# A change to a kernel

A Trainium2 kernel in raw Bass. Each change is traced through the code before it is run; then its result is given, and at the end why.

## The inputs

From the reference program:

~~~python
D_MODEL = 1024
BATCH = 1
SEQ = 512
DEPTH = 2
N_A_LAYERS = DEPTH // 2
N_B_LAYERS = DEPTH - N_A_LAYERS
HEAD_DIM = 64
RWKV_HEADS = D_MODEL // HEAD_DIM
D_DECAY_LORA = max(32, int(round(1.8 * D_MODEL ** 0.5 / 32)) * 32)
D_AAA_LORA = max(32, int(round(1.8 * D_MODEL ** 0.5 / 32)) * 32)
D_MV_LORA = max(32, int(round(1.3 * D_MODEL ** 0.5 / 32)) * 32)
D_GATE_LORA = max(32, int(round(0.6 * D_MODEL ** 0.8 / 32)) * 32)
GN_EPS = 64e-5
N_Q_HEADS = D_MODEL // HEAD_DIM
N_KV_HEADS = 2
GROUP = N_Q_HEADS // N_KV_HEADS
WINDOW = 128
BLOCK = WINDOW
FFN_DIM = 4 * D_MODEL
RMS_EPS = 1e-6
DEPTH_2 = 1
CTX_LEN = 256
GRID_W = 64
RET_W = D_MODEL // 2
RET_HEADS = 4
RET_HEAD_DIM = RET_W // RET_HEADS
FOURIER_W = D_MODEL - RET_W
FOURIER_GROUPS = 4
FOURIER_GROUP_DIM = FOURIER_W // FOURIER_GROUPS
MIX_W = RET_W + FOURIER_W
IN_W = 4 * RET_W + FOURIER_W
D_FF = ((8 * D_MODEL // 3 + 127) // 128) * 128
CONV_WIDTH = 3
CHUNK = 128
ROPE_BASE = 10000.0
NORM_EPS = 1e-6
def setup_inputs(seed=0):
    out = dict(first_inputs(seed))
    for name, value in second_inputs(seed + 1).items():
        if name != "x":
            out[name + "_2"] = value
    return out
def setup_inputs(seed=0):
    import zlib
    import numpy as np
    out = dict(_drawn_inputs(seed))
    spreads = {}
    factors = {'a_w1': 8.0,
     'a_w2': 8.0,
     'a_gn_g': 5.183,
     'a_gn_b': 4.317,
     'kv_norm': 8.0,
     'k_gain': 8.0,
     'b_q_gain': 8.0,
     'b_sinks': 96.64,
     'b_ada_2': 2.683,
     'g_mix_pre_2': 2.745,
     'g_mix_post_2': 17.422,
     'g_ffn_pre_2': 3.058,
     'g_ffn_post_2': 17.031,
     'conv_b_2': 25.625}
    for name, (base, spread) in spreads.items():
        noise = np.random.default_rng([zlib.crc32(name.encode()), seed]).standard_normal(out[name].shape)
        drawn = base * np.exp(spread * noise) if base else spread * noise
        out[name] = __import__('jax').numpy.asarray(drawn.astype(out[name].dtype))
    for name, factor in factors.items():
        out[name] = (out[name] * factor).astype(out[name].dtype)
    return out
~~~

## The kernel

This version passes the check below. Parts that the changes do not touch are left out, as marked.

~~~python
import math
from contextlib import ExitStack, contextmanager
import numpy as np
import concourse.bass as bass
from concourse import mybir
F32 = mybir.dt.float32
F32R = mybir.dt.float32r
ALU = mybir.AluOpType
ACT = mybir.ActivationFunctionType
AX = mybir.AxisListType
P = 128
C = 1024
CB = C // P
T = 512
TB = T // P
HEADS = 16
HD = 64
# ... lines 18 to 20 left out
CTX = 256
# ... lines 22 to 28 left out
HC = 64
NCH = T // HC
COLS = {}
def _columns():
    at = 0
    for name, n in (
        ("ln_mix0", 8), ("ln_mix1", 8), ("ln_mlp0", 8), ("ln_mlp1", 8), ("mu", 48), ("a0", 8),
# ... lines 36 to 42 stand in the diff
    return at
N_COLS = _columns()
# ... lines 45 to 47 left out
def constants():
# ... lines 49 to 64 left out
    for cb in range(CB):
        sel[i, cb, 2 * cb + i // 64] = 1.0
    selt = np.zeros((P, CB * P), np.float32)
    selt[:HEADS] = sel.transpose(2, 1, 0).reshape(HEADS, CB * P)
    seg, col = np.arange(2 * (HC + 1))[None, :] // (HC + 1), np.arange(2 * (HC + 1))[None, :] % (HC + 1)
    tri = (t // HC == seg) * ((t % HC < col) * 1.0 - (t % HC < HC // 2))
# ... lines 71 to 77 stand in the diff
    pos = np.arange(T, dtype=np.float64)
    n_freq = P // 4
    freqs = 10000.0 ** (-np.arange(n_freq, dtype=np.float32) / n_freq)
# ... lines 81 to 98 left out
        self.sem, self.name, self.book, self.n = sem, name, book, 0
        self.first, self.marks = 0, None
    def step(self, *marks):
        self.n += 1
        for m in marks:
            self.book[self.name, m] = self.n
            if self.marks is not None:
                self.marks.append(m)
        return 1
    def at(self, what, loop=None, ago=0):
        v = what if isinstance(what, int) else self.book[self.name, what] if "built" in self.book else self.book.get((self.name, what), 1)
        if loop is None:
            return v
        per = self.book.get((self.name, "per turn", loop.name), 1)
        return loop.i * per + (v - ago * per if (self.name, what) in self.book or isinstance(what, int) else 1)
    def begin(self):
        self.first, self.marks = self.n, []
# ... lines 116 to 128 left out
def program(nc, t, out, book):
    ctx = ExitStack()
    with ctx:
        KB = 1024
        base = 16640
        def at(name, kb, shape, dt=F32):
            return nc.alloc_sbuf_tensor_at(name, [P] + list(shape), dt, offset=base + int(kb * KB))
        slab = ctx.enter_context(nc.sbuf_tensor("slab", [P, (229368 - base) // 4 - 8], F32))
        vec = at("vec", 0, [N_COLS])
        sqs = at("sqs", 2, [N_SQ * P])
        sel = at("sel", 10, [CB, HEADS])
# ... lines 140 to 145 stand in the diff
        wlo = [at(f"wlo{s}", 48 + 4 * s, [1024], F32R) for s in range(SLOTS)]
        A0 = 64
        def sq(name):
            return sqs[:, SQ_AT[name] * P:(SQ_AT[name] + 1) * P]
        def col(name, j=0):
            return vec[:, COLS[name] + j:COLS[name] + j + 1]
        PB = [ctx.enter_context(nc.psum_tensor(f"bank{i}", [P, 512], F32)) for i in range(8)]
        def sem(name):
            return ctx.enter_context(nc.semaphore(name))
        STEP = {}
# ... lines 156 to 166 left out
        def turns(eng, owner, name, n, units):
            mine = [s for s in STEP.values() if s.owner == owner]
            for s in mine:
                s.begin()
            with eng.Fori(0, n) as i:
                yield Loop(name, i, units)
            for s in mine:
                s.end(name, n, units)
        w_raw = [sem(f"w_raw{s}") for s in range(SLOTS)]
        w_hi, w_lo = sem("w_hi"), sem("w_lo")
        phase = sem("phase")
        in_c, in_k, in_v, in_tri = sem("in_c"), sem("in_k"), sem("in_v"), sem("in_tri")
        in_ctx, rc_out, rc_in = sem("in_ctx"), sem("rc_out"), sem("rc_in")
# ... lines 180 to 183 left out
        def phase_done(who):
            phases[who] += 1
            return 4 * phases[who]
        def turn(v, loop):
            return v if loop is None else loop.i * loop.units + v
        lin, x_sum = STEP["pe_lin"], STEP["dve_mlp"]
        def used(u, loop):
            if loop is not None and u < loop.first:
                return lin.at(("used", u + loop.units), loop, ago=1)
            return lin.at(("used", u), loop)
# ... lines 194 to 198 left out
        def x_done(stage, m):
            key = ("x", stage, m)
            return x_sum.at(("last", key) if ("dve_mlp", ("last", key)) in book else key)
        kdup, in_a, in_t = sem("kdup"), sem("in_a"), sem("in_t")
        in_mod = [sem(f"in_mod{i}") for i in range(4)]
        UR, UWO, UM0 = 0, 24, 32
        UKV = UM0 + 64
        UQ = UKV + 4
        UBO = UQ + 8
        UM1 = UBO + 8
        UCTX = UM1 + 64
        UIN = UCTX + 8
# ... lines 211 to 258 left out
        inh, inl = lambda8("inh", 64, F32R), lambda8("inl", 80, F32R)
        TG = [at(f"TG{p}", 96 + 2 * p, [T]) for p in range(2)]
        TV = [at(f"TV{p}", 100 + 2 * p, [T]) for p in range(2)]
        G2, X = lambda8("G2", 160), lambda8("X", 176)
        hidh, hidl = lambda8("hidh", 96, F32R), lambda8("hidl", 112, F32R)
# ... lines 264 to 271 left out
        QF = lambda8("QF", 144)
        BAND = at("BAND", 160, [3, 2 * P])
        S1 = [at(f"S1_{i}", 128 + 2 * i, [T]) for i in range(3)]
# ... lines 275 to 284 left out
        CX = at("CX", 144, [CB, CTX])
        chh, chl = at("chh", 128, [CB, CTX], F32R), at("chl", 136, [CB, CTX], F32R)
        RC = at("RC", 152, [CTX])
        CT = [at(f"CT{i}", 153 + i, [CTX]) for i in range(2)]
# ... lines 289 to 313 left out
        CWT = [at(f"CWT{i}", 200 + 0.125 * i, [4, 2, 2]) for i in range(2)]
# ... lines 315 to 366 left out
        rsp = nc.dram_tensor("rc_spill", (P, CTX), F32).ap()
# ... lines 368 to 372 left out
        def _(sp):
# ... lines 374 to 418 left out
                    sp.wait_ge(dmo.sem, dmo.at(("sum", tag, k - 4), lp))
# ... lines 420 to 422 left out
                    sp.wait_ge(dmo.sem, turn_before(dmo, lambda g: ("sum", g, k + 4), tag, lp))
                sp.dma_start(ADW[k % 4][:], t["w_ada_2"][k * P:(k + 1) * P, bass.ds(n * AC, AC)]).then_inc(in_mod[k % 4], 16)
            def load_turn(layer, u0, tag, n, lp):
                for j in range(8):
                    load(u0 + j, t["mlp_w1"][layer, j * P:(j + 1) * P, bass.ds(n * 1024, 1024)], loop=lp)
                    if layer == 1 and j >= 2:
                        load_modulation(j - 2, tag, n, lp)
                for j in range(8):
# ... lines 431 to 443 stand in the diff
                     dst=lambda r: r[:, 0:512].rearrange("p (a n) -> p a n", a=2))
            sp.dma_start(CPOS[:], t["k_cpos"]).then_inc(in_a, 16)
            sp.dma_start(BAND[:], t["k_band"]).then_inc(in_c, 16)
            for j in range(8):
                load(UQ + j, rows(t["b_wq"], j))
# ... lines 449 to 458 stand in the diff
                load(UIN + j, rows(t["w_in_2"], j))
            sp.wait_ge(lin.sem, lin.at(("used", UCTX + 7)))
            for dst, name in ((COS[:], "k_cos"), (SIN[:], "k_sin"), (RAMP[:], "k_ramp"), (AFT[:], "k_after"), (BEF[:], "k_before"),
# ... lines 462 to 465 left out
            for j in range(4):
                load(UIN + 16 + j, t["w_in_2"][2 * j * P:(2 * j + 2) * P, 2048:2560].rearrange("(a p) n -> p a n", p=P),
                     dst=lambda r: r[:].rearrange("p (a n) -> p a n", a=2))
# ... lines 469 to 484 left out
        def _(act):
# ... lines 486 to 497 left out
                        act.wait_ge(pn.sem, pn.at(("sum", name, kb - 2)))
                    act.activation(SQT[kb % 2][:, :n], xb(kb), ACT.Square).then_inc(an.sem, an.step(("sq", name, kb)))
                act.wait_ge(pn.sem, pn.at(("sum", name, CB - 1)))
                act.activation(RS[:, :n], PB[0][:, :n], ACT.Sqrt, scale=1.0 / C, bias=small[:, 0:1]).then_inc(an.sem, an.step(("root", name)))
            act.wait_ge(STEP["dve_norm"].sem, STEP["dve_norm"].at("eps"))
# ... lines 503 to 508 left out
                    act.wait_ge(STEP["dve_norm"].sem, STEP["dve_norm"].at(("h", kb)))
                else:
                    act.wait_ge(pl.sem, pl.at(("used", n - CB)))
# ... lines 512 to 522 left out
                    act.wait_ge(dm.sem, dm.at(("lo", v - NR)))
# ... lines 524 to 528 left out
                act.activation(xmh[v % NR][:], XM[v % NR][:], ACT.Copy).then_inc(am.sem, am.step(("hi", v)))
# ... lines 530 to 561 left out
                    act.wait_ge(lin.sem, lin.at(("bank", v // 8, m)))
                    act.activation((K_, R, V)[p][:, 4 * half + m, :], PB[m][:], ACT.Copy).then_inc(aprep.sem, aprep.step(("taken", v // 8, m)))
            def squares(cb):
                act.wait_ge(aprep.sem, aprep.at(("taken", cb // 4, cb % 4)))
# ... lines 566 to 640 left out
            act.activation(KNI[0:HEADS, :], PB[4][0:HEADS, :], ACT.Sqrt, scale=1.0 / HD, bias=small[0:HEADS, 1:2]).then_inc(ag.sem, ag.step("root"))
            for cb in range(CB):
                act.wait_ge(STEP["pool_gn"].sem, STEP["pool_gn"].at(("o", cb)))
                act.activation(inh[:, cb, :], TV[cb % 2][:], ACT.Copy).then_inc(ag.sem, ag.step(("hi", cb)))
            act.drain().then_inc(phase, 1)
            act.wait_ge(phase, phase_done("act"))
            amlp, akv, aat = STEP["act_mlp"], STEP["act_kv"], STEP["act_att"]
            dmlp = STEP["dve_mlp"]
            def split_run(u0, n, loop=None):
                for u in range(u0, u0 + n):
                    split_hi(u + 3, loop)
            def gained_hi(name, dst, gain, kb):
                act.activation(dst[:, kb, :], X[:, kb, :], ACT.Copy, scale=col(gain, kb)).then_inc(an.sem, an.step(("hi", name, kb)))
            def square_of(name, kb, block_):
                if kb >= 4:
                    act.wait_ge(pn.sem, pn.at(("sum", name, kb - 4)))
                act.activation(SQ4[kb % 4][:], block_, ACT.Square).then_inc(an.sem, an.step(("sq", name, kb)))
            def root_of(name, bank):
                act.wait_ge(pn.sem, pn.at(("sum", name, CB - 1)))
# ... lines 660 to 694 stand in the diff
            for kb in range(3):
                gained_hi("q", hidh, "ln_mix1", kb)
            split_run(UKV + 1, 3)
# ... lines 698 to 721 left out
            pa, da = STEP["pe_att"], STEP["dve_att"]
            NT = 32
            for i in range(NT + 5):
                if i < NT:
                    act.wait_ge(da.sem, da.at(("nm", i)))
                    st = small[:, 2 + 16 * (i % 4):]
# ... lines 728 to 734 stand in the diff
                    act.wait_ge(pa.sem, pa.at(("tr", k)))
# ... lines 736 to 738 left out
                if i >= 4 and (i - 4) % 2 == 1 and i - 4 < NT:
                    k = i - 4
                    pr_ = k // 2
                    cb, nn = divmod(pr_, 2)
# ... lines 743 to 747 left out
            dad, drt, dff = (STEP["dve_" + n] for n in ("ada", "ret", "ffn"))
# ... lines 749 to 752 left out
            act.activation(LT[1][:, 0:8], LT[1][:, 0:8], ACT.Exp, scale=-1.0).then_inc(aad.sem, aad.step("eabs"))
            split_run(UBO, 8)
# ... lines 755 to 765 stand in the diff
                        ready(kb)
                    if kb >= 2:
                        act.wait_ge(pn.sem, pn.at(("sum", name, kb - 2)))
# ... lines 769 to 776 stand in the diff
                if kb == 3:
                    split_run(UCTX, 1)
            split_run(UCTX + 1, 3)
# ... lines 780 to 789 left out
                act.wait_ge(lin.sem, lin.at(("bank", "ctx", 2 * tb + 1)))
# ... lines 791 to 793 left out
                act.activation(VC[tb][:], PB[2 * tb + 1][:], ACT.Copy).then_inc(art.sem, art.step(("kv", tb)))
# ... lines 795 to 802 left out
                act.wait_ge(lin.sem, lin.at(("bank", "g", m)))
# ... lines 804 to 816 left out
                act.activation(inh[:, 4 + g, :], PB[2 + g % 2][:], ACT.Copy).then_inc(af.sem, af.step(("hi", g)))
# ... lines 818 to 833 left out
                    act.wait_ge(prt.sem, prt.at(("sum", h - 1)))
                act.activation(TQ[0][:], PB[4 + h % 2][:], ACT.Square).then_inc(art.sem, art.step(("sq", h)))
                if h >= 2:
                    act.wait_ge(drt.sem, drt.at(("lo", h - 2)))
                act.activation(RET[h % 2][:], PB[4 + h % 2][:], ACT.Copy).then_inc(art.sem, art.step(("o", h)))
                act.wait_ge(prt.sem, prt.at(("sum", h)))
                if h >= 1:
                    act.wait_ge(drt.sem, drt.at(("n", h - 1)))
                act.activation(RR[:], PB[6][:], ACT.Sqrt, scale=1.0 / P, bias=small[:, 0:1]).then_inc(art.sem, art.step(("root", h)))
                act.wait_ge(drt.sem, drt.at(("ret", h)))
                act.activation(inh[:, h, :], RET[h % 2][:], ACT.Copy).then_inc(art.sem, art.step(("hi", h)))
# ... lines 845 to 862 left out
                        act.wait_ge(lin.sem, lin.at(("bank", name, q, 2 * j + hf), loop))
# ... lines 864 to 877 left out
        def _(dve):
# ... lines 879 to 884 left out
                dve.wait_ge(an.sem, an.at(("root", name)))
# ... lines 886 to 921 left out
                dve.tensor_tensor(xml[v % NR][:], XM[v % NR][:], xmh[v % NR][:].bitcast(F32), ALU.subtract).then_inc(dm.sem, dm.step(("lo", v)))
# ... lines 923 to 932 left out
                dve.wait_ge(aprep.sem, aprep.at(("taken", cb // 4, cb % 4)))
# ... lines 934 to 954 left out
                dve.wait_ge(aprep.sem, aprep.at(("taken", 2 + cb // 4, cb % 4)))
# ... lines 956 to 1051 left out
            dve.wait_ge(ag.sem, ag.at("root"))
# ... lines 1053 to 1055 left out
                dve.wait_ge(ag.sem, ag.at(("hi", cb)))
                dve.tensor_tensor(inl[:, cb, :], TV[cb % 2][:], inh[:, cb, :].bitcast(F32), ALU.subtract).then_inc(dg.sem, dg.step(("lo", cb)))
# ... lines 1058 to 1061 left out
                    dve.wait_ge(dg.sem, dg.at(("lo", cb - 2)))
# ... lines 1063 to 1073 left out
            dve.drain().then_inc(phase, 1)
            dve.wait_ge(phase, phase_done("dve"))
# ... lines 1076 to 1094 stand in the diff
                    nm = name + tag
                    def hidden_lo(m):
                        dve.wait_ge(amlp.sem, amlp.at(("hh", nm, m), lp))
                        dve.wait_ge(STEP["pool_mlp"].sem, STEP["pool_mlp"].at(("hs", nm, m), lp))
                        dve.tensor_tensor(hidl[:, m, :], HS[m % 4][:], hidh[:, m, :].bitcast(F32), ALU.subtract).then_inc(dmlp.sem, dmlp.step(("hl", nm, m)))
                    def modulation_sum(k):
                        past = {"a": 0, "b": 32, "c": 96}[tag] + 16 * (k // 4 + 1)
                        dve.wait_ge(in_mod[k % 4], past if lp is None else lp.i * 32 + past)
                        for v in range(2):
                            w, c_, acc = ADW[k % 4][:, 0:AX_ if v else AC], LT[0][:, 8 * v + k:8 * v + k + 1], ADS[v][:]
                            if k == 0:
                                dve.tensor_scalar(acc, w, c_, None, ALU.mult).then_inc(dmo.sem, dmo.step(("sum", tag, v, k), ("sum", tag, k)))
                            else:
# ... lines 1108 to 1114 stand in the diff
                        dve.wait_ge(lin.sem, lin.at(("bank", nm + "up", m), lp))
                        if m >= 4:
                            dve.wait_ge(amlp.sem, amlp.at(("hh", nm, m - 4), lp))
                            dve.wait_ge(STEP["pool_mlp"].sem, STEP["pool_mlp"].at(("hs", nm, m - 4), lp))
                        dve.scalar_tensor_tensor(HR[m % 4][:], PB[m][:], 0.0, RS[:], ALU.max, ALU.mult).then_inc(dmlp.sem, dmlp.step(("r", nm, m)))
                        if layer == 1 and m == 3:
                            dve.wait_ge(pad.sem, pad.at(("columns", tag), lp))
                            cols = PB[0][:, 0:24].rearrange("p (a b) -> p a b", b=2)
                            to = lambda n, at0: slice(at0 + n * {"a": 0, "c": 3}[tag], at0 + n * {"a": 0, "c": 3}[tag] + n) if lp is None else bass.ds(lp.i * n + n + at0, n)
                            dve.tensor_copy(adac[:, to(4, 0), :], cols[:, 0:4, :]).then_inc(dmo.sem, dmo.step())
                            dve.tensor_copy(adac[:, to(8, 16), 0:1], cols[:, 4:12, 0:1]).then_inc(dmo.sem, dmo.step(("columns", tag)))
                        if m >= 2:
# ... lines 1127 to 1149 stand in the diff
            split_run(UKV + 1, 3)
            dve.wait_ge(dn.sem, k)
            dve.wait_ge(lin.sem, lin.at(("bank", "kv", 0)))
            dve.tensor_tensor(KF[:], PB[1][:], RS[:], ALU.mult).then_inc(dk.sem, dk.step("kf"))
            dve.wait_ge(lin.sem, lin.at(("bank", "kv", 1)))
# ... lines 1155 to 1162 left out
            for m in range(CB):
                dve.wait_ge(lin.sem, lin.at(("bank", "q", m)))
# ... lines 1165 to 1173 stand in the diff
            pa = STEP["pe_att"]
            NT = 32
            for i in range(NT + 5):
                if i < NT:
                    h, nn = 2 * (i // 4) + i % 2, (i // 2) % 2
                    st = small[:, 2 + 16 * (i % 4):]
# ... lines 1180 to 1196 stand in the diff
                    dve.wait_ge(aat.sem, aat.at(("exp", k)))
                    dve.tensor_tensor(st[:, 6:8], st[:, 2:4], st[:, 4:6], ALU.add).then_inc(da.sem, da.step())
# ... lines 1199 to 1203 left out
                    for b in range(2):
                        pb = S1[k % 3][:, b * 256:(b + 1) * 256]
# ... lines 1206 to 1249 left out
            for tb in range(2):
                for d in range(2):
# ... lines 1252 to 1258 stand in the diff
                dve.tensor_tensor(adac[:, 0:16, :], adac[:, 0:16, :], b_ada[:, 0:16].unsqueeze(2).to_broadcast([P, 16, 2]), ALU.add).then_inc(dmo.sem, dmo.step())
                dve.tensor_tensor(adac[:, 16:48, 0], adac[:, 16:48, 0], b_ada[:, 16:48], ALU.add).then_inc(dmo.sem, dmo.step("mod"))
# ... lines 1261 to 1272 left out
                dve.wait_ge(dmlp.sem, dmlp.at(("hl", "mlp1c", CB - 1)))
# ... lines 1274 to 1278 left out
                    dve.wait_ge(aad.sem, aad.at(("hi", name, kb)))
                    dve.scalar_tensor_tensor(dst_l[:, kb, :n], tmp[kb % 2][:, :n], shift(kb), dst_h[:, kb, :n].bitcast(F32), ALU.add, ALU.subtract).then_inc(dad.sem, dad.step(("lo", name, kb)))
                for kb in range(CB):
                    if kb >= 2:
                        dve.wait_ge(dad.sem, dad.at(("lo", name, kb - 2)))
# ... lines 1284 to 1298 left out
                dve.wait_ge(lin.sem, lin.at(("bank", "qk", m)))
# ... lines 1300 to 1414 left out
            dve.wait_ge(fill, 48)
            add_normed(FO, GFP, X2, dff, "out")
# ... lines 1417 to 1424 stand in the diff
            def total(name, bank):
                pe.wait_ge(STEP["act_norm"].sem, STEP["act_norm"].at(("part", name)))
                pe.matmul(bank[:], sq("ones"), PART[name][:], start=True, stop=True).then_inc(pn.sem, pn.step(("total", name)))
# ... lines 1428 to 1662 left out
            for cb in range(CB):
                if cb >= 2:
                    pe.wait_ge(STEP["dve_gn"].sem, STEP["dve_gn"].at(("t2", cb - 2)))
                pe.matmul(PB[5 + cb % 2][:], selt[0:HEADS, chunk(cb)], KNI[0:HEADS, :], start=True, stop=True).then_inc(pg.sem, pg.step(("bc1", cb)))
                pe.matmul(PB[cb % 2][:], selt[:, chunk(cb)], RKS[:], start=True, stop=True).then_inc(pg.sem, pg.step(("bc2", cb)))
# ... lines 1668 to 1674 stand in the diff
                    if k == 0 and m == 0 and zero is not None:
                        pe.wait_ge(zero[0].sem, zero[0].at(zero[1], loop))
                    product(PB[m][:], u0 + k, chunk(m), mh[:, k, :], ml[:, k, :], k == 0, k == CB - 1).then_inc(
                        lin.sem, lin.step(("bank", stage, m), ("used", u0 + k)))
                for k in range(CB):
                    if ready is not None:
# ... lines 1681 to 1695 stand in the diff
            dmo = STEP["dve_mod"]
            def mlp(layer, u0, name, prev):
                def rooted():
                    pe.wait_ge(STEP["act_norm"].sem, STEP["act_norm"].at(("root", name)))
                def work(tag, u, lp):
# ... lines 1701 to 1707 stand in the diff
                    if layer == 1:
                        pe.wait_ge(dmlp.sem, dmlp.at(("r", nm, 0), lp))
                        pe.wait_ge(dmo.sem, dmo.at(("sum", tag, CB - 1), lp))
                        for b in range(AC // P):
                            for v in range(2 if b < AX_ // P else 1):
                                mm = pe.matmul(PB[0][:, 2 * b + v:2 * b + v + 1], ADS[v][:, chunk(b)], sq("ones")[:, 0:1], start=True, stop=True)
                        mm.then_inc(pad.sem, pad.step(("columns", tag)))
                        wide(u + 8, hidh, hidl, nm, lp, ready=(dmlp, ("hl", nm)), free=evicted, zero=(dmo, ("columns", tag)))
# ... lines 1716 to 1743 stand in the diff
                pe.wait_ge(dk.sem, dk.at("vf"))
# ... lines 1745 to 1747 left out
            def key_value_taken():
# ... lines 1749 to 1755 stand in the diff
            pe.wait_ge(dk.sem, dk.at("qni"))
# ... lines 1757 to 1763 left out
            pa, aat, da = STEP["pe_att"], STEP["act_att"], STEP["dve_att"]
            NT = 32
            for i in range(NT + 3):
                if i < NT:
                    cb, nn, par = i // 4, (i // 2) % 2, i % 2
# ... lines 1769 to 1807 left out
            for k in range(CB):
                pe.wait_ge(dad.sem, dad.at(("lo", "ctx", k)))
                pe.wait_ge(w_lo, UCTX + k + 1)
                for tb in range(2):
                    for hf in range(2):
                        if k == 0:
# ... lines 1814 to 1822 stand in the diff
                for tb in range(2):
                    pe.wait_ge(art.sem, art.at(("kv", tb)))
# ... lines 1825 to 1829 left out
            def states_taken():
# ... lines 1831 to 1837 stand in the diff
                    if k == 0:
                        pe.wait_ge(drt.sem, drt.at(("qk", tb)))
# ... lines 1840 to 1934 left out
        def _(pool):
# ... lines 1936 to 1968 left out
            def mlp(layer, name):
                def work(tag, lp):
                    nm = name + tag
                    for m in range(CB):
                        pool.wait_ge(STEP["dve_mlp"].sem, STEP["dve_mlp"].at(("r", nm, m), lp))
                        if m >= 4:
# ... lines 1975 to 1987 stand in the diff
            pool.drain().then_inc(phase, 1)
            pool.wait_ge(phase, phase_done("pool"))
# ... lines 1990 to 1997 left out
def layout(x, a):
# ... lines 1999 to 2005 left out
    parts = {
# ... lines 2007 to 2010 left out
        "sinks": down(a["b_sinks"][0]), "c": blocks(a["c_2"][0]), "c_ctx": blocks(a["c_ctx_2"]), "b_ada": blocks(a["b_ada_2"][0]),
        "g_mix_pre": blocks(a["g_mix_pre_2"][0]), "g_mix_post": blocks(a["g_mix_post_2"][0]), "g_ffn_pre": blocks(a["g_ffn_pre_2"][0]),
# ... lines 2013 to 2020 stand in the diff
        arr[n] = f(a[n])[0]
    lora = np.zeros((4, P, C), np.float32)
# ... lines 2023 to 2051 left out
~~~

## The check

Each version is built for the chip and then run in the instruction-level simulator with its race detector on. The run must end, and the outputs must be finite and agree with the reference within bounds. A version can fail by a data race, a semaphore race, a deadlock, NaN or inf, wrong values, a read of memory that it has not written, or a refusal by the build. The simulator fills memory that was never written with NaN and refuses most reads of bytes that still belong to an earlier tile.

## Change 1, to the kernel above

~~~diff
--- before.py
+++ after.py
@@ -36,7 +36,7 @@
         ("k_k", 8), ("k_a", 8), ("r_k", 8), ("gn_g", 8), ("gn_b", 8), ("kv_norm", 8), ("k_gain", 1),
         ("q_gain", 1), ("sinks", 16), ("c", 8), ("c_ctx", 8), ("b_ada", 48), ("g_mix_pre", 8),
         ("g_mix_post", 8), ("g_ffn_pre", 8), ("g_ffn_post", 8), ("decay", 8), ("conv_w", 132),
-        ("conv_b", 44),
+        ("conv_b", 44), ("rise", 8),
     ):
         COLS[name] = at
         at += n
@@ -71,7 +71,7 @@
     d = t + P - np.arange(2 * P)[None, :]
     band = np.where((d >= 0) & (d < P), d, 1e32)
     first = np.where(np.arange(2 * P)[None, :] < P, 1e32, band)
-    band = np.stack([first, band, band], 1)
+    band = -np.stack([first, band, band], 1)
     e = np.arange(896)[None, :] - 384 - i[:, None]
     after = np.maximum(e, 0).astype(np.float32)
     before = np.maximum(-e, 0).astype(np.float32)
@@ -140,6 +140,7 @@
         selt = at("selt", 10.5, [CB * P])
         adac = at("adac", 14.5, [48, 2])
         small = at("small", 14.875, [96])
+        QG, SINKM = small[:, 67:75], small[:, 75:91]
         SLOTS = 4
         raw = [at(f"raw{s}", 16 + 4 * s, [1024]) for s in range(SLOTS)]
         whi = [at(f"whi{s}", 32 + 4 * s, [1024], F32R) for s in range(SLOTS)]
@@ -431,13 +432,17 @@
                     if layer == 1 and j < 2:
                         load_modulation(6 + j, tag, n, lp)
                     load(u0 + 8 + j, t["mlp_w2"][layer, bass.ds(n * 1024 + j * P, P), :], loop=lp)
+                    if layer == 1 and tag == "c" and j == 2:
+                        sp.wait_ge(dmo.sem, dmo.at(("sum", "c", CB - 1)))
+                        sp.wait_ge(rc_out, 16)
+                        sp.dma_start(RC[:], rsp).then_inc(rc_in, 16)
+                        sp.dma_start(CX[:], t["ctx"]).then_inc(in_ctx, 16)
             def load_mlp(layer, u0, name):
                 load_turn(layer, u0, "a", 0, None)
-                with turns(sp, "sp", name, 3 - layer, 16) as lp:
+                with turns(sp, "sp", name, 2, 16) as lp:
                     lp.first = u0 + 16
                     load_turn(layer, u0 + 16, "b", lp.i + 1, lp)
-                if layer == 1:
-                    load_turn(layer, u0 + 48, "c", 3, None)
+                load_turn(layer, u0 + 48, "c", 3, None)
             load_mlp(0, UM0, "mlp0")
             for j in range(4):
                 load(UKV + j, t["w_kv"][2 * j * P:(2 * j + 2) * P, :].rearrange("(a p) n -> p a n", p=P),
@@ -449,10 +454,6 @@
             for j in range(8):
                 load(UBO + j, rows(t["b_wo"], j))
             load_mlp(1, UM1, "mlp1")
-            sp.wait_ge(dmo.sem, dmo.at(("sum", "c", CB - 1)))
-            sp.wait_ge(rc_out, 16)
-            sp.dma_start(RC[:], rsp).then_inc(rc_in, 16)
-            sp.dma_start(CX[:], t["ctx"]).then_inc(in_ctx, 16)
             for j in range(8):
                 load(UCTX + j, rows(t["w_in_2"], j, 512))
             for j in range(6):
@@ -660,35 +661,40 @@
                 act.activation(PART[name][:], bank[:], ACT.Copy).then_inc(an.sem, an.step(("part", name)))
                 act.wait_ge(pn.sem, pn.at(("total", name)))
                 act.activation(RS[:], bank[:], ACT.Sqrt, scale=1.0 / (32 * C), bias=small[:, 0:1]).then_inc(an.sem, an.step(("root", name)))
-            def x_stats(name, prev, dst, gain, last_unit, root=True):
-                for kb in range(CB):
+            def x_stats(name, prev, dst, gain, last_unit, order):
+                for what, kb in order:
                     act.wait_ge(x_sum.sem, x_done(prev, kb))
-                    square_of(name, kb, X[:, kb, :])
-                    if kb == CB - 1:
-                        act.wait_ge(lin.sem, used(last_unit, None))
-                    gained_hi(name, dst, gain, kb)
-                if root:
-                    root_of(name, PB[0])
+                    if what == "square":
+                        square_of(name, kb, X[:, kb, :])
+                    else:
+                        if kb == CB - 1:
+                            act.wait_ge(lin.sem, used(last_unit, None))
+                        gained_hi(name, dst, gain, kb)
+            first_half = [(what, kb) for kb in range(4) for what in ("hi", "square")]
+            inputs_first = first_half + [("hi", kb) for kb in range(4, CB)] + [("square", kb) for kb in range(4, CB)]
+            squares_first = first_half + [("hi", 4), ("hi", 5)] + [("square", kb) for kb in range(4, CB)] + [("hi", 6), ("hi", 7)]
             def mlp(layer, u0, name, prev, last_unit):
-                x_stats(name, prev, inh, f"ln_mlp{layer}", last_unit)
+                x_stats(name, prev, inh, f"ln_mlp{layer}", last_unit, inputs_first)
+                split_run(u0, 1)
+                root_of(name, PB[0])
                 def work(tag, u, lp):
                     nm = name + tag
-                    split_run(u, 8, lp)
+                    split_run(*((u + 1, 7) if tag == "a" else (u, 8)), lp)
                     for m in range(CB):
                         act.wait_ge(dmlp.sem, dmlp.at(("r", nm, m), lp))
                         act.activation(hidh[:, m, :], HR[m % 4][:], ACT.Square).then_inc(amlp.sem, amlp.step(("hh", nm, m)))
-                    split_run(u + 8, 8, lp)
+                    split_run(u + 8, 3, lp)
+                    if layer == 1 and tag == "c":
+                        modulated_hi("ctx", chh, CT, lambda kb: adac[:, kb, 1:2], CTX)
+                    split_run(u + 11, 5, lp)
                 work("a", u0, None)
-                with turns(act, "act", name, 3 - layer, 16) as lp:
+                with turns(act, "act", name, 2, 16) as lp:
                     lp.first = u0 + 16
                     work("b", u0 + 16, lp)
-                if layer == 1:
-                    work("c", u0 + 48, None)
+                work("c", u0 + 48, None)
             split_run(UWO, 8)
             mlp(0, UM0, "mlp0", "wo", UWO + 7)
-            act.drain().then_inc(phase, 1)
-            act.wait_ge(phase, phase_done("act"))
-            x_stats("kv", "mlp0b", inh, "kv_norm", UM0 + 63, root=False)
+            x_stats("kv", "mlp0c", inh, "kv_norm", UM0 + 63, squares_first)
             dk = STEP["dve_kv"]
             split_run(UKV, 1)
             root_of("kv", PB[0])
@@ -728,7 +734,7 @@
                     h = 2 * (i // 4) + i % 2
                     for b in range(2):
                         pb = S1[i % 3][:, b * 256:(b + 1) * 256]
-                        act.activation(pb, pb, ACT.Exp, bias=st[:, b:b + 1], accum_out=st[:, 2 + b:3 + b]).then_inc(aat.sem, aat.step())
+                        act.activation(pb, pb, ACT.Exp, scale=-1.0, bias=st[:, b:b + 1], accum_out=st[:, 2 + b:3 + b]).then_inc(aat.sem, aat.step())
                     act.activation(st[:, 4:6], st[:, 0:2], ACT.Exp, bias=col("sinks", h)).then_inc(aat.sem, aat.step(("exp", i)))
                 if 2 <= i < NT + 2:
                     k = i - 2
@@ -755,11 +761,11 @@
             act.wait_ge(dmo.sem, dmo.at("cpos"))
             wc = WC[:].rearrange("p a b c -> p (a b c)")
             act.activation(wc, wc, ACT.Exp).then_inc(aad.sem, aad.step("wc"))
-            mlp(1, UM1, "mlp1", "bo", UBO + 7)
             def modulated_hi(name, dst, tmp, shift, n=T, only=range(CB)):
                 for kb in only:
                     act.wait_ge(dad.sem, dad.at(("t", name, kb)))
                     act.activation(dst[:, kb, :n], tmp[kb % 2][:, :n], ACT.Identity, bias=shift(kb)).then_inc(aad.sem, aad.step(("hi", name, kb)))
+            mlp(1, UM1, "mlp1", "bo", UBO + 7)
             def stats_of(name, block_, ready=None, n=T):
                 for kb in range(CB):
                     if ready is not None:
@@ -769,8 +775,6 @@
                     act.activation(SQT[kb % 2][:, :n], block_(kb), ACT.Square).then_inc(an.sem, an.step(("sq", name, kb)))
                 act.wait_ge(pn.sem, pn.at(("sum", name, CB - 1)))
                 act.activation(RS[:, :n], PB[0][:, :n], ACT.Sqrt, scale=1.0 / C, bias=small[:, 0:1]).then_inc(an.sem, an.step(("root", name)))
-            act.wait_ge(dmlp.sem, dmlp.at(("hl", "mlp1c", CB - 1)))
-            modulated_hi("ctx", chh, CT, lambda kb: adac[:, kb, 1:2], CTX)
             for kb in range(CB):
                 act.wait_ge(x_sum.sem, x_done("mlp1c", kb))
                 square_of("lat", kb, X[:, kb, :])
@@ -1076,19 +1080,25 @@
             dmlp, dk, da = STEP["dve_mlp"], STEP["dve_kv"], STEP["dve_att"]
             amlp, akv, aat, pkv = STEP["act_mlp"], STEP["act_kv"], STEP["act_att"], STEP["pe_kv"]
             dve.memset(small[:, 66:67], 64 * RMS_EPS).then_inc(dn.sem, dn.step("eps64"))
+            dve.tensor_scalar(QG, vec[:, COLS["rise"]:COLS["rise"] + CB], col("q_gain"), None, ALU.mult).then_inc(dn.sem, dn.step())
+            dve.tensor_scalar(SINKM, vec[:, COLS["sinks"]:COLS["sinks"] + HEADS], -1.0, None, ALU.mult).then_inc(dn.sem, dn.step("heads"))
             def split_run(u0, n, loop=None):
                 for u in range(u0, u0 + n):
                     split_lo(u + 3, loop)
-            def add_x(stage, loop=None):
+            def add_x(stage, loop=None, follow=None):
                 for m in range(CB):
                     dve.wait_ge(lin.sem, lin.at(("bank", stage, m), loop))
                     dve.tensor_tensor(X[:, m, :], X[:, m, :], PB[m][:], ALU.add).then_inc(dmlp.sem, dmlp.step(("x", stage, m)))
+                    if follow is not None and m in (2, 5):
+                        name, dst_h, dst_l, gain = follow
+                        gained_lo(name, dst_h, dst_l, gain, (m // 3,))
             def gained_lo(name, dst_h, dst_l, gain, only=range(CB)):
                 for kb in only:
                     dve.wait_ge(an.sem, an.at(("hi", name, kb)))
                     dve.scalar_tensor_tensor(dst_l[:, kb, :], X[:, kb, :], col(gain, kb), dst_h[:, kb, :].bitcast(F32), ALU.mult, ALU.subtract).then_inc(dn.sem, dn.step(("lo", name, kb)))
-            def mlp(layer, u0, name, at_end=None):
-                gained_lo(name, inh, inl, f"ln_mlp{layer}")
+            def mlp(layer, u0, name, at_end=None, follow=None):
+                gained_lo(name, inh, inl, f"ln_mlp{layer}", range(2, CB))
+                split_run(u0, 1)
                 k = rstd(name)
                 dve.wait_ge(dn.sem, k)
                 def work(tag, u, lp):
@@ -1108,7 +1118,8 @@
                                 dve.wait_ge(dmo.sem, dmo.at(("sum", tag, v, k - 1), lp))
                                 dve.scalar_tensor_tensor(acc, w, c_, acc, ALU.mult, ALU.add).then_inc(dmo.sem, dmo.step(("sum", tag, v, k), ("sum", tag, k)))
                     for k in range(CB):
-                        split_run(u + k, 1, lp)
+                        if tag != "a" or k > 0:
+                            split_run(u + k, 1, lp)
                         if layer == 1:
                             modulation_sum(k)
                     for m in range(CB):
@@ -1127,23 +1138,21 @@
                             hidden_lo(m - 2)
                     hidden_lo(6)
                     hidden_lo(7)
-                    split_run(u + 8, 8, lp)
-                    if tag == "c":
+                    split_run(u + 8, 3, lp)
+                    if tag == "c" and at_end is not None:
                         at_end()
-                    add_x(nm, lp)
+                    split_run(u + 11, 5, lp)
+                    add_x(nm, lp, follow if tag == "c" else None)
                 work("a", u0, None)
-                with turns(dve, "dve", name, 3 - layer, 16) as lp:
+                with turns(dve, "dve", name, 2, 16) as lp:
                     lp.first = u0 + 16
                     work("b", u0 + 16, lp)
-                if layer == 1:
-                    work("c", u0 + 48, None)
+                work("c", u0 + 48, None)
             split_run(UWO, 8)
-            add_x("wo")
-            mlp(0, UM0, "mlp0")
-            dve.drain().then_inc(phase, 1)
-            dve.wait_ge(phase, phase_done("dve"))
+            add_x("wo", follow=("mlp0", inh, inl, "ln_mlp0"))
+            mlp(0, UM0, "mlp0", follow=("kv", inh, inl, "kv_norm"))
             dve.memset(QNI[:], 0.0).then_inc(dk.sem, dk.step("qnz"))
-            gained_lo("kv", inh, inl, "kv_norm")
+            gained_lo("kv", inh, inl, "kv_norm", range(2, CB))
             split_run(UKV, 1)
             k = rstd("kv")
             gained_lo("q", hidh, hidl, "ln_mix1", range(3))
@@ -1165,9 +1174,10 @@
                 dve.tensor_tensor(QF[:, m, :], PB[m][:], RS[:], ALU.mult).then_inc(dk.sem, dk.step(("q", m)))
             dve.wait_ge(akv.sem, akv.at("qroot"))
             dve.reciprocal(QNI[0:HEADS, :], QNI[0:HEADS, :]).then_inc(dk.sem, dk.step("qni"))
+            dve.wait_ge(dn.sem, dn.at("heads"))
             for cb in range(CB):
                 dve.wait_ge(pkv.sem, pkv.at(("qbc", cb)))
-                dve.scalar_tensor_tensor(QF[:, cb, :], QF[:, cb, :], col("q_gain"), PB[1 + cb % 2][:], ALU.mult, ALU.mult).then_inc(dk.sem, dk.step(("qn", cb)))
+                dve.scalar_tensor_tensor(QF[:, cb, :], QF[:, cb, :], QG[:, cb:cb + 1], PB[1 + cb % 2][:], ALU.mult, ALU.mult).then_inc(dk.sem, dk.step(("qn", cb)))
             dve.wait_ge(in_c, 16 * 10)
             dve.drain().then_inc(phase, 1)
             dve.wait_ge(phase, phase_done("dve"))
@@ -1180,17 +1190,13 @@
                     dve.wait_ge(pa.sem, pa.at(("s", i)))
                     if i >= 3:
                         dve.wait_ge(pa.sem, pa.at(("tr", i - 3)))
-                    dve.scalar_tensor_tensor(S1[i % 3][:].rearrange("p (a b) -> p a b", a=2), BAND[:, nn:nn + 2, :],
-                                                        -(2.0 ** (-8.0 * (h + 1) / HEADS)),
-                                                        PB[i % 4][:].rearrange("p (a b) -> p a b", a=2), ALU.mult, ALU.add).then_inc(da.sem, da.step(("taken", i)))
-                    k = da.n
-                    dve.wait_ge(da.sem, k)
                     if i >= 4:
                         dve.wait_ge(da.sem, da.at(("den", i - 4)))
-                    dve.tensor_reduce(st[:, 8:10], S1[i % 3][:].rearrange("p (a b) -> p a b", a=2), AX.X, ALU.max).then_inc(da.sem, da.step())
-                    k = da.n
-                    dve.wait_ge(da.sem, k)
-                    dve.tensor_scalar(st[:, 0:2], st[:, 8:10], col("sinks", h), -1.0, ALU.max, ALU.mult).then_inc(da.sem, da.step(("nm", i)))
+                    for b in range(2):
+                        half = slice(b * 256, (b + 1) * 256)
+                        dve.tensor_tensor_reduce(S1[i % 3][:, half], PB[i % 4][:, half], BAND[:, nn + b, :], -(2.0 ** (-8.0 * (h + 1) / HEADS)),
+                                                 SINKM[:, h:h + 1], ALU.add, ALU.min, st[:, b:b + 1]).then_inc(
+                            da.sem, da.step(*([("taken", i), ("nm", i)] if b else [])))
                 if 1 <= i <= NT:
                     k = i - 1
                     st = small[:, 2 + 16 * (k % 4):]
@@ -1252,7 +1258,7 @@
                     dve.tensor_scalar(WC[:, tb, d, :], LG[:, 4 * d:4 * d + 4], CPOS[:, 2 * tb + d:2 * tb + d + 1], None, ALU.mult).then_inc(dmo.sem, dmo.step("cpos"))
                     dve.wait_ge(dmo.sem, dmo.n)
             split_run(UBO, 8)
-            add_x("bo")
+            add_x("bo", follow=("mlp1", inh, inl, "ln_mlp1"))
             def modulations():
                 b_ada = vec[:, COLS["b_ada"]:COLS["b_ada"] + 48]
                 dve.wait_ge(dmo.sem, dmo.at(("columns", "c")))
@@ -1417,8 +1423,8 @@
         @block.tensor
         def _(pe):
             pn, pl = STEP["pe_norm"], STEP["pe_lora"]
-            def sums4(name, bank):
-                for kb in range(CB):
+            def sums4(name, bank, kbs):
+                for kb in kbs:
                     g = kb % 4
                     pe.wait_ge(STEP["act_norm"].sem, STEP["act_norm"].at(("sq", name, kb)))
                     pe.matmul(bank[32 * g:32 * g + 32, :], sq("ones")[:, 0:32], SQ4[g][:], start=kb < 4, stop=kb >= 4).then_inc(pn.sem, pn.step(("sum", name, kb)))
@@ -1668,7 +1674,8 @@
             pe.drain().then_inc(phase, 1)
             pe.wait_ge(phase, phase_done("pe"))
             dmlp = STEP["dve_mlp"]
-            def wide(u0, mh, ml, stage, loop=None, ready=None, free=None, zero=None, late=(), after=None, late_after=None):
+            def wide(u0, mh, ml, stage, loop=None, ready=None, free=None, zero=None, late=(), after=None):
+                banks = [m for m in late if isinstance(m, int)]
                 def block_(k, m):
                     if k == 0 and free is not None:
                         pe.wait_ge(free[0].sem, free[1](m))
@@ -1681,15 +1688,17 @@
                         pe.wait_ge(ready[0].sem, ready[0].at((*ready[1], k), loop))
                     pe.wait_ge(w_lo, turn(u0 + k + 1, loop))
                     for m in (*range(1, CB), 0) if k == 0 and zero is not None else range(CB):
-                        if not (k < 3 and m in late):
+                        if not (k < 3 and m in banks):
                             block_(k, m)
-                    if after is not None and k in after:
-                        after[k]()
-                    if k == 2 and late:
-                        late_after()
+                        if after is not None and (k, m) in after:
+                            after[k, m]()
+                    if k == 2:
                         for m in late:
-                            for k2 in range(3):
-                                block_(k2, m)
+                            if isinstance(m, int):
+                                for k2 in range(3):
+                                    block_(k2, m)
+                            else:
+                                m()
             pad, prt, pf = (STEP["pe_" + n] for n in ("ada", "ret", "four"))
             aad, art, af = (STEP["act_" + n] for n in ("ada", "ret", "four"))
             dad, drt, df, dff = (STEP["dve_" + n] for n in ("ada", "ret", "four", "ffn"))
@@ -1701,7 +1710,8 @@
                     nm = name + tag
                     if tag == "a":
                         wide(u, inh, inl, nm + "up", lp, ready=(STEP["dve_norm"], ("lo", name)), free=(x_sum, lambda m: x_done(prev, m)),
-                             late=(0,), after={0: lambda: sums4(name, PB[0]), 1: lambda: total(name, PB[0])}, late_after=rooted)
+                             late=(rooted, 0), after={(0, 7): lambda: sums4(name, PB[0], range(4)), (1, 7): lambda: sums4(name, PB[0], range(4, CB)),
+                                                      (2, 4): lambda: total(name, PB[0])})
                     else:
                         wide(u, inh, inl, nm + "up", lp, free=(x_sum, lambda m: turn_before(x_sum, lambda g: ("x", name + g, m), tag, lp)))
                     evicted = (dmlp, lambda m: dmlp.at(("r", nm, m), lp))
@@ -1716,28 +1726,25 @@
                     else:
                         wide(u + 8, hidh, hidl, nm, lp, ready=(dmlp, ("hl", nm)), free=evicted)
                 work("a", u0, None)
-                with turns(pe, "pe", name, 3 - layer, 16) as lp:
+                with turns(pe, "pe", name, 2, 16) as lp:
                     lp.first = u0 + 16
                     work("b", u0 + 16, lp)
-                if layer == 1:
-                    work("c", u0 + 48, None)
+                work("c", u0 + 48, None)
             wide(UWO, inh, inl, "wo")
             mlp(0, UM0, "mlp0", "wo")
-            pe.drain().then_inc(phase, 1)
-            pe.wait_ge(phase, phase_done("pe"))
             pkv, dk = STEP["pe_kv"], STEP["dve_kv"]
             for j in range(4):
                 pe.wait_ge(w_lo, UKV + j + 1)
                 for a in range(2):
                     kb = 2 * j + a
                     pe.wait_ge(STEP["dve_norm"].sem, STEP["dve_norm"].at(("lo", "kv", kb)))
+                    if kb == 7:
+                        total("kv", PB[0])
                     for m in range(2):
                         product(PB[1 + m][:], UKV + j, slice(a * 256 + m * P, a * 256 + (m + 1) * P), inh[:, kb, :], inl[:, kb, :], kb == 0, kb == 7).then_inc(
                             lin.sem, lin.step(("bank", "kv", m), ("used", UKV + j)))
-                if j == 1:
-                    sums4("kv", PB[0])
-                if j == 2:
-                    total("kv", PB[0])
+                if j in (1, 2):
+                    sums4("kv", PB[0], range(4 * j - 4, 4 * j))
             def key_value():
                 pe.wait_ge(STEP["act_kv"].sem, STEP["act_kv"].at("ksq"))
                 pe.matmul(PB[3][:], sq("blk64"), HS[2][:], start=True, stop=True).then_inc(pkv.sem, pkv.step("kmean"))
@@ -1749,7 +1756,7 @@
                 pe.wait_ge(STEP["act_kv"].sem, STEP["act_kv"].at("kroot"))
                 pe.wait_ge(STEP["act_kv"].sem, STEP["act_kv"].at("vk"))
             pe.wait_ge(STEP["act_norm"].sem, STEP["act_norm"].at(("root", "kv")))
-            wide(UQ, hidh, hidl, "q", ready=(STEP["dve_norm"], ("lo", "q")), late=(1, 2, 3, 4), after={1: key_value}, late_after=key_value_taken)
+            wide(UQ, hidh, hidl, "q", ready=(STEP["dve_norm"], ("lo", "q")), late=(key_value_taken, 1, 2, 3, 4), after={(1, 7): key_value})
             for cb in range(CB):
                 pe.wait_ge(STEP["act_kv"].sem, STEP["act_kv"].at(("qsq", cb)))
                 pe.matmul(PB[0][0:HEADS, :], sel[:, cb, :], SQT[cb % 2][:], start=cb == 0, stop=cb == CB - 1).then_inc(pkv.sem, pkv.step(("qsum", cb)))
@@ -1814,9 +1821,10 @@
                             pe.wait_ge(x_sum.sem, x_done("mlp1c", 2 * tb + hf))
                         token_product(PB[2 * tb + hf][:], UCTX + k, slice(512 * hf, 512 * hf + 512), chh[:, k, chunk(tb)], chl[:, k, chunk(tb)], k == 0, k == CB - 1).then_inc(
                             lin.sem, lin.step(("bank", "ctx", 2 * tb + hf), ("used", UCTX + k)))
-                if k == 2:
+                if k == 1:
                     pe.wait_ge(x_sum.sem, x_done("mlp1c", 4))
-                    sums4("lat", PB[4])
+                if k in (1, 2):
+                    sums4("lat", PB[4], range(4 * k - 4, 4 * k))
                 if k == 3:
                     total("lat", PB[4])
             def states():
@@ -1831,7 +1839,7 @@
                 for d in range(2):
                     pe.wait_ge(art.sem, art.at(("state", d)))
             pe.wait_ge(STEP["act_norm"].sem, STEP["act_norm"].at(("root", "lat")))
-            wide(UIN, inh, inl, "qk", ready=(dad, ("lo", "lat")), free=(x_sum, lambda m: x_done("mlp1c", m)), late=(0, 1, 2, 3), after={1: states}, late_after=states_taken)
+            wide(UIN, inh, inl, "qk", ready=(dad, ("lo", "lat")), free=(x_sum, lambda m: x_done("mlp1c", m)), late=(states, 2, 3, states_taken, 0, 1))
             for k in range(CB):
                 pe.wait_ge(w_lo, UIN + 8 + k + 1)
                 for tb in range(TB):
@@ -1975,13 +1983,10 @@
                             pool.wait_ge(STEP["dve_mlp"].sem, STEP["dve_mlp"].at(("hl", nm, m - 4), lp))
                         pool.tensor_tensor(HS[m % 4][:], HR[m % 4][:], HR[m % 4][:], ALU.mult).then_inc(STEP["pool_mlp"].sem, STEP["pool_mlp"].step(("hs", nm, m)))
                 work("a", None)
-                with turns(pool, "pool", name, 3 - layer, 16) as lp:
+                with turns(pool, "pool", name, 2, 16) as lp:
                     work("b", lp)
-                if layer == 1:
-                    work("c", None)
+                work("c", None)
             mlp(0, "mlp0")
-            pool.drain().then_inc(phase, 1)
-            pool.wait_ge(phase, phase_done("pool"))
             for j in range(2):
                 for par in range(2):
                     pool.memset(KD[j][par][:], 0.0).then_inc(STEP["pool_mlp"].sem, STEP["pool_mlp"].step("kd"))
@@ -2013,8 +2018,9 @@
         "g_ffn_post": blocks(a["g_ffn_post_2"][0]),
         "decay": np.concatenate([down(a["ret_decay_fwd_2"][0]), down(a["ret_decay_bwd_2"][0])], 1),
         "conv_w": blocks(a["conv_w_2"][0]), "conv_b": blocks(a["conv_b_2"][0]),
+        "rise": 2.0 ** (8.0 * (2 * np.arange(CB)[None, :] + np.arange(P)[:, None] // HD + 1) / HEADS),
     }
-    arr["vec"] = np.ascontiguousarray(np.concatenate([parts[n] for n in COLS], 1))
+    arr["vec"] = np.ascontiguousarray(np.concatenate([f(parts[n]).astype(np.float32) for n in COLS], 1))
     assert arr["vec"].shape == (P, N_COLS)
     arr["a_w_rkv"] = f(a["a_w_rkv"])[0]
     for n in ("a_wo", "b_wq", "b_wo", "a_w1", "a_w2", "a_a1", "a_a2", "a_g1", "a_g2", "w_ada_2", "w_in_2", "w_out_2", "w_up_2", "w_down_2"):
~~~

### Trace

**1. Hunks in order.**
- Columns: `rise` (8) appended to `vec`. `band` negated. `QG`, `SINKM` are views of `small`, columns 67..74 and 75..90.
- sp: the `RC`/`CX` loads move inside turn "c" of mlp1, after unit u0+10. Layer 0 becomes a + 2 loop turns + c.
- act: `x_stats` takes an order. Unit u0+3 is split before `root_of`. The ctx modulation moves inside turn c. The phase after mlp0 is removed. Exp gets scale -1.
- dve: `QG`, `SINKM` written; `follow` puts `lo` 0 and 1 inside `add_x`; `at_end` runs earlier; phase removed; one `tensor_tensor_reduce` per half of `S1`.
- pe: `sums4` in halves; `wide` with `after[(k, m)]` and callables in `late`; phase removed; kv, lat and qk orders changed.
- pool: mlp0 as a/b/c, phase removed. Host: `rise` added, `vec` cast.

**2. Columns and small.** The list sums to 32+48+8 = 88 through `a0`, 137 through `k_gain`, 138 with `q_gain`, 154 with `sinks`, 258 with `decay`, 390, 434, then 442. 442*4 = 1768 bytes, under the 2048 before `sqs`. `rise` has shape [128, 8]. In `small`, the four `st` slots cover 2..65, eps64 is 66, and the new views end at 90 < 96. Any other uses of columns above 66 would lie in parts left out.

**3. Attention algebra.** Is the sign kept? Head h = 2cb + p//64, and `rise` = 2^(8(h+1)/16) = 1/slope, so the bank holds s/slope. Adding -band and multiplying by -slope gives slope*band - s, the negated logit. MIN seeded with -sink gives -max(logit, sink), which is the old `nm` for each half. `scale=-1.0` with `bias=st[:, b:b+1]` gives exp(logit - max). Masked entries become about +1e32*slope, hence exp of a huge negative number, 0. The sink exponential `st[:, 0:2]` + sink is unchanged. For h=15, rise is 256 and slope 2^-8, consistent. This rests on the instruction applying its scale before the reduction. One input is in PSUM and one in SBUF, which the Trainium skill's PSUM page permits for VectorE (at most one tensor from PSUM); the scalar is a pointer operand.

**4. Attention hazards.** i=0 writes `S1[0]` and `st[0:2]`, with "taken" and "nm" on the b=1 increment. Both halves increment `da`, so waiting for the second count includes the first. At i=4, `st` slot 0 is rewritten; the wait for `("den", 0)` now precedes both writes, and den 0 follows `("exp", 0)`. `S1[i % 3]` waits for `("tr", i - 3)`. At i=31 the same waits name den 27 and tr 28. The removed chain had no other consumer: `st[:, 8:10]` is no longer read in the printed lines. `QG` is guarded by `dn.at("heads")`; `SINKM` was written after it and carries that count, and a later barrier follows.

**5. SP moved load.** Can it block the dve instruction that it waits for? `sum c 7` follows `split_run(u + 7, 1)`, which is `split_lo(u+10)`. `load(u0 + 8 + j)` with j=2 is unit u+10 and is issued before the wait. Modulations 6 and 7 were loaded at j=0,1. The dve can therefore reach sum 7, and sp continues with u+11. The wait on the last sum and `rc_out` travel with the DMAs.

**6. ctx in turn c.** act splits u+11..u+13, then waits for `("t", "ctx", kb)`. dve splits the same units, then enters `at_end`. Unit u+13 needs u+9 used, down k=1, which needs no ctx result. Both resume with u+14..u+18, so neither order crosses. act lost its wait on `("hl", "mlp1c", 7)` before writing `chh` at 128. Is it replaced? dve still has `dve.wait_ge(dmlp.sem, dmlp.at(("hl", "mlp1c", CB - 1)))` ahead of the ctx tiles, and act waits for those. `chh`, `chl` and `CT` occupy 128..144 and 153..155, outside `hidh`/`hidl` (96..128) that PE is still reading.

**7. mlp "a".** PE: k=0 banks 1..7, sums 0..3, k=1, sums 4..7, k=2 up to m=4, total, m=5..7, root wait, bank 0 for k=0..2. act: hi and square 0..3, hi 4..7, squares 4..7. Square 4 waits for sum 0, which needs only lo 0 and unit u0. Total needs `part`; act reaches it after splitting u0+3, whose slot was freed by the previous stage's last unit. dve's split of u0+3 precedes `rstd`, so k=3 receives its weights. Bank 0 is free at the first sum because the bank-7 wait for `x_done(prev, 7)` includes x 0.

**8. `follow`.** After x 2 comes lo 0, after x 5 comes lo 1. For "wo", does this overwrite `inl[:, 0, :]` while PE reads it? Bank completion occurs at k=7, and the TensorE page says matmuls complete in program order, so blocks k=0 and 1 are finished. Row 7 has `used(last_unit, None)` on act, inherited through hi 7. The remaining `range(2, CB)` is issued in the next stage; all eight rows are covered once.

**9. Layer 0 as a/b/c.** Units: 16 + 2*16 + 16 = 64; tag c starts at u0+48 with slice n=3. All five engines changed together, with the same structure layer 1 already uses. kv now names `mlp0c`.

**10. Barrier removed, kv banks.** All four participants drop one phase, so `4 * phases[who]` stays equal. PE's first kv product writes PB[1] and PB[2] after `("lo", "kv", 0)`. Are they still being read? dve issues x 0, x 1, x 2, then lo 0. The skill's PSUM page calls the VectorE queue strict FIFO, so lo 0's completion places both bank reads behind it. This order crosses from `dmlp` to `dn`, so it rests on engine order and not on a counted wait. PB[0] sums wait for sq, hence x. The q banks 5..7 follow root kv, which descends from `x_done("mlp0c", 7)`.

**11. kv progress.** Sums 0..3 run after kb=3, letting squares 4..7 go; hi 4 and hi 5 precede them, so kb 4 and 5 pass; sums 4..7 follow at j=2. hi 6, hi 7, and unit UKV+3 then let j=3 run. `part` is ready for the total at kb=7. `hidh` rows for q are written after hi 7's wait on UM0+63. Those for `hidl` follow bank mlp0c 7.

**12. Unfenced memsets.** `KD` by pool and `QNI` by dve now run without the barrier. Their addresses are in parts left out, so overlap with `HR`, `HS` or `hidl` cannot be settled.

**13. lat and qk.** The lat sums at k=1 keep the x 4 wait for PB[4]; squares 4..7 are released by sums 0..3. For qk, banks 2 and 3 now run between `states` and its taken wait. Their ctx readers are covered by `art.at(("kv", tb))` at the top of `states`. Which banks the state products use is left out; two states fit banks 0 and 1, the ones held back.

**14. Weighing.** No printed line yields a fault. The riskiest new access is the kv product into PB[2], closed by lo 0 being issued after x 2 on VectorE. Residual risks are the placement of `KD`/`QNI`, the state banks and the reduce instruction's exact semantics. The forecast is a pass.

Verdict before the run: it passes the check (chance of passing: 77 in 100).

### Result

The version passed the check. It also gave the right result on a Trainium2 chip.

## Why change 1 passed

A near version deadlocked:

~~~text
DeadlockException: Deadlock detected!
simulate(): machine quiescent with 16 timeline(s) still parked — deadlock:
  The program has branches, so an instruction said to be still to come may never run.
  Core 0: ACT is stuck at I-2644 (EventSemaphore, just before kernel.p
~~~

From that version to this one:

~~~diff
--- before.py
+++ after.py
@@ -695,6 +695,4 @@
             split_run(UWO, 8)
             mlp(0, UM0, "mlp0", "wo", UWO + 7)
-            act.drain().then_inc(phase, 1)
-            act.wait_ge(phase, phase_done("act"))
             x_stats("kv", "mlp0c", inh, "kv_norm", UM0 + 63, squares_first)
             dk = STEP["dve_kv"]
@@ -1154,6 +1152,4 @@
             add_x("wo", follow=("mlp0", inh, inl, "ln_mlp0"))
             mlp(0, UM0, "mlp0", follow=("kv", inh, inl, "kv_norm"))
-            dve.drain().then_inc(phase, 1)
-            dve.wait_ge(phase, phase_done("dve"))
             dve.memset(QNI[:], 0.0).then_inc(dk.sem, dk.step("qnz"))
             gained_lo("kv", inh, inl, "kv_norm", range(2, CB))
@@ -1737,6 +1733,4 @@
             wide(UWO, inh, inl, "wo")
             mlp(0, UM0, "mlp0", "wo")
-            pe.drain().then_inc(phase, 1)
-            pe.wait_ge(phase, phase_done("pe"))
             pkv, dk = STEP["pe_kv"], STEP["dve_kv"]
             for j in range(4):
@@ -1994,6 +1988,4 @@
                 work("c", None)
             mlp(0, "mlp0")
-            pool.drain().then_inc(phase, 1)
-            pool.wait_ge(phase, phase_done("pool"))
             for j in range(2):
                 for par in range(2):
~~~

The likeliest place to break was the new `follow=("kv", inh, inl, "kv_norm")` on `mlp(0, ...)`. Inside turn "c", after x 2, VectorE runs `gained_lo`, whose `dve.wait_ge(an.sem, an.at(("hi", name, kb)))` needs hi 0 of kv. ScalarE issues that hi in `x_stats("kv", "mlp0c", ...)`.

In the near version, ScalarE first meets `act.wait_ge(phase, phase_done("act"))`. The count of `4 * phases[who]` needs an arrival from every participant, and VectorE's stands after its `mlp(0, ...)`. VectorE waits for hi 0, while ScalarE waits for VectorE's arrival: a cycle on every schedule. The message says ACT is stuck at I-2644, an EventSemaphore. It does not name the partner, so the pair is likely, but the lines that differ are exactly these barriers.

With the barrier gone, ScalarE goes from its last split to `act.wait_ge(x_sum.sem, x_done(prev, kb))`. For hi 0 this needs x 0, which VectorE issues before lo 0. For hi 1 it needs x 1, also earlier, and square 0 needs no kv sum. The cycle is open.

The deciding rule comes from the code: a wait inside a phase must not need an increment issued after that phase's barrier. The `follow` calls for "wo" and "bo" show no such barrier between producer and consumer.

The trace in hindsight. The forecast was right, but no step decided the real risk. Step 10 checks the phase count ("so `4 * phases[who]` stays equal") and the bank reads that the barrier used to cover, and never sees that kv `follow` makes a cycle with the barrier where it stood.

Step 7 is false in "needs only lo 0 and unit u0": sum 0 also needs sq 0 and, through `free`, x 1 to x 7 of the previous stage. These wait at most on hi 0 and hi 1, so no cycle arises.

Step 3 rests on a guess about the reduce instruction; steps 12 and 13 on left-out addresses and state banks. The simulator run met no fault there, and the chip run gave the right values; neither prints those lines.

To carry over. When work of the next stage is pulled ahead of a phase barrier, check on which side of that barrier each engine issues the increments it waits for; here removing the barrier opened the cycle that arose once VectorE awaited kv's hi inside `mlp0`.
